# Two layers of latent attention, long convolutions and an expert-choice feed-forward

A Trainium2 kernel in raw Bass, and a series of changes to it. Each change is traced through the code, then its result is given.

The kernel keeps 256 tokens of width 1024 in SBUF as two token tiles `x3[:, t]` and runs two layers over them. The sync engine streams weights into `ring` and `region`, the tensor engine forms products in eight PSUM banks, the scalar engine applies activations and copies, and the vector engine does most of the remaining elementwise work. In each layer, attention and a spectral convolution are merged and projected back into `x3`; a router then picks 32 tokens for each of 16 experts, handled in four groups of four. The expert gate slabs alternate between `wg_a[0]` and `wg_a[1]`, each with its own load semaphore, and the remaining weights are reloaded as they are used up. All order between engines comes from explicit semaphores, most of whose awaited counts grow by a fixed amount per layer, group or expert.

## The inputs

The reference program's inputs, by name, type and shape:

~~~text
x: float32 [1, 256, 1024]
norm1_w: float32 [2, 1024]
w_in: float32 [2, 1024, 5792]
q_a_norm_w: float32 [2, 384]
w_q_b: float32 [2, 384, 1536]
kv_a_norm_w: float32 [2, 256]
w_kv_b: float32 [2, 256, 2048]
q_norm_w: float32 [2, 96]
k_norm_w: float32 [2, 96]
short_conv_w: float32 [2, 3, 3072]
short_conv_b: float32 [2, 3072]
filt_w1: float32 [2, 33, 64]
filt_b1: float32 [2, 64]
filt_freq1: float32 [2, 64]
filt_w2: float32 [2, 64, 64]
filt_b2: float32 [2, 64]
filt_freq2: float32 [2, 64]
filt_w3: float32 [2, 64, 2048]
filt_skip: float32 [2, 2, 1024]
w_attn_branch: float32 [2, 1024, 1024]
w_hyena_branch: float32 [2, 1024, 1024]
w_out: float32 [2, 1024, 1024]
norm2_w: float32 [2, 1024]
router_w: float32 [2, 1024, 16]
expert_w_gate: float32 [2, 16, 1024, 1408]
expert_w_up: float32 [2, 16, 1024, 1408]
expert_w_down: float32 [2, 16, 1408, 1024]
~~~

## The kernel

This version passes the check below. Parts that the changes do not touch are left out, as marked.

~~~python
from contextlib import ExitStack
import concourse.bass as bass
from concourse import mybir
F32 = mybir.dt.float32
ALU = mybir.AluOpType
ACT = mybir.ActivationFunctionType
AX = mybir.AxisListType
ds = bass.ds
P = 128
D, S, DEPTH = 1024, 256, 2
SB, DB = S // P, D // P
NH, NOPE, ROPE, VD = 16, 64, 32, 64
QK = NOPE + ROPE
HALF = ROPE // 2
QR, KVR = 384, 256
LAT = QR + ROPE + KVR
QB, KVB = QR // P, KVR // P
E, FF = 16, 1408
CAP = 2 * S // E
GROUP = P // CAP
NG = E // GROUP
CT = P // CAP
FB = 3
FT = FB * P
NF_TILES = FF // P
TILES = [[FB * j + b for j in range(CT) if FB * j + b < NF_TILES] for b in range(FB)]
QW = [min(FT, FF - FT * j) for j in range(CT)]
ROWS_LAST = CAP * len(TILES[FB - 1])
NF = 384
HW = 512
WARM = 5
EPS = 1e-6
FREE = 1
X_FREE = 3
UNIT = DB * 512
NU, RING, RING_UNITS = 17, 5, 14
SLOT_AT = (0, 4096, 9856, 13952, 18176)
SLOT = DB * FF
M1AT = 8192
M2AT = M1AT + DB * LAT
IA = DB + 1
UP_TAIL = 5
A_COLS = IA * FF
GBU = 2 * SLOT - A_COLS
SPARE = 3584
REGION = 12 * 1024 + SPARE + DB * S + 3072
SCR = NF_TILES * D + A_COLS - REGION
def unit_slot(n):
    return (n + 4) % RING
def uT_block(b):
    return b // 4 % 3 * DB + b // 12 * 4 + b % 4
UNITS_IN_SLOT = [sum(unit_slot(n) == s for n in range(RING_UNITS)) for s in range(RING)]
C_ID = 0
C_COS = P
C_SIN = C_COS + SB * HALF
C_IOTA = C_SIN + SB * HALF
C_ONES = C_IOTA + P
C_EPS = C_ONES + 1
C_SUM = C_EPS + 1
C_F = C_SUM + E
C_IF = C_F + NF
C_FEAT = C_IF + 4 * P
C_TRI = C_FEAT + S
C_N = C_TRI + P
NK = NF // 4
KSC = QR + KVR
TWO_PI = 6.283185307179586
TWO_PI_PARTS = (6.28125, 0.0019350051879882812, 3.0199159795074593e-07)
ROUND = 12582912.0
PI_BELOW = 3.1415925
V_N1, V_QA, V_KVA = 0, DB, DB + QB
V_CW = V_KVA + KVB
V_CB = V_CW + 3 * 24
V_SKIP = V_CB + 24
V_FB1 = V_SKIP + 16
V_N = V_FB1 + 4
W_N2, W_RT = 0, DB
EP = 32
W_N = DB + DB * EP
def build(nc, x, vecs, fvecs, qkw_in, consts_in, decay_in, w_lat, w_q_b, units_in,
          filt12, filt3, w_ga, w_gbu, w_down, w_down_last, out):
    with ExitStack() as ctx:
        def sb(name, cols):
            return ctx.enter_context(nc.sbuf_tensor(name, [P, cols], F32))
        def sem(name):
            return ctx.enter_context(nc.semaphore(name))
        ring = sb("ring", 2 * SLOT)
        region = sb("region", REGION + 24 * S)
        R = region[:, 0:12 * 1024]
        aT_t = region[:, 12 * 1024 + SPARE:12 * 1024 + SPARE + DB * S]
        W = region[:, 12 * 1024 + SPARE + DB * S:12 * 1024 + SPARE + DB * S + 3072]
# ... lines 92 to 100 left out
        ps_t = ctx.enter_context(nc.psum_tensor("ps", [P, 8, 512], F32))
        def bank(b, n=512, off=0, rows=P, row0=0):
            return ps_t[row0:row0 + rows, b, off:off + n]
        ident = cst[:, C_ID:C_ID + P]
# ... lines 105 to 141 left out
        gsel = uT_t[:, SCR + 2048:SCR + 2304].rearrange("p (b c) -> p b c", b=SB)
        gselT = uT_t[:, SCR + 2304:SCR + 2560]
        sil = uT_t[:, SCR + 2560:SCR + 2560 + FT]
        hid_e = sil
        pick = uT_t[:, SCR + 2560 + FT:SCR + 2816 + FT].rearrange("p (b c) -> p b c", b=SB)
        hT = late[:, 0:FT]
        lgT = o_sb[:, 3 * S:4 * S]
        work = o_sb[0:E, S:2 * S]
        picked = o_sb[:, 2 * S:2 * S + SB * E]
        top8 = late[0:E, FT:FT + 8]
        aff = late[:, FT + 16:FT + 16 + SB * E].rearrange("p (b e) -> p b e", b=SB)
        pos = late[:, FT + 48:FT + 48 + SB * E].rearrange("p (b e) -> p b e", b=SB)
        ones = cst[:, C_ONES:C_ONES + 1]
# ... lines 155 to 178 left out
        def unit(n):
            if n >= RING_UNITS:
                return R[:, (n - RING_UNITS) * UNIT:(n - RING_UNITS + 1) * UNIT]
            a = SLOT_AT[unit_slot(n)]
            return ring[:, a:a + UNIT]
        def unit8(n):
            return unit(n).rearrange("p (i c) -> p i c", i=DB)
        wkv = unit(0).rearrange("p (i c) -> p i c", i=KVB)
# ... lines 187 to 196 left out
        qkT_psum qkT_act score_psum max_dve exp_act p_dve pT_psum pT_dve pv_psum oT_act
        f3_psum h_dve habs_act habs_pool dft_psum hsum_psum hodd_act spec_dve
        zT_psum z_act zf_psum odd_act b_dve prod_dve yf_dve y_psum post_dve
        gate_psum branch_psum sig_act merged_dve
        wout_psum xmid_dve n2_dve norm2_rms xn2_act xn2T_psum xn2T_dve xn2T_act lgT_psum lgT_dve lg_psum lmax_dve lexp_act
        aff_dve affT_psum left_dve leftT_psum picked_dve rank_psum
        pick_dve xs_psum xs_dve gsel_dve gselT_psum gselT_act gate_h gate_a gate_done up_done sil_act hid_dve hT_psum hT_dve
        o_half_psum o_psum o_act o_dve y2_psum x_dve""".split()
        s = {n: sem(n) for n in names}
        x_in = [sem(f"x_in{t}") for t in range(SB)]
        wlat_in = [sem(f"wlat_in{k}") for k in range(2)]
        wd_in = [sem(f"wd_in{b}") for b in range(3)]
        wga_in = [sem(f"wga_in{i}") for i in range(2)]
# ... lines 210 to 213 left out
        def _(sp):
            for L in range(DEPTH):
# ... lines 216 to 226 left out
                if L == 0:
                    for t in range(SB):
                        sp.dma_start(x3[:, t], x[0, t * P:(t + 1) * P]).then_inc(x_in[t], 16)
                else:
                    sp.wait_ge(s["post_dve"], L * 4 + FREE)
                    sp.dma_start(vec[:, :], vecs[L]).then_inc(s["vec_in"], 16)
                sp.wait_ge(s["up_done"], L * E + FREE)
                for k in range(2):
                    cols = slice(DB * LAT // 2 * k, DB * LAT // 2 * (k + 1))
                    sp.dma_start(ring[:, M1AT + cols.start:M1AT + cols.stop], w_lat[L, :, cols]).then_inc(wlat_in[k], 16)
                sp.dma_start(unit(1), units_in[L, 1]).then_inc(unit_in[unit_slot(1)], 16)
                sp.dma_start(m2, w_q_b[L].rearrange("(i p) c -> p i c", p=P)).then_inc(s["wqb_in"], 16)
                sp.dma_start(unit(0), units_in[L, 0]).then_inc(unit_in[unit_slot(0)], 16)
                sp.dma_start(qkw[:, :], qkw_in[ds(L, 1), :].to_broadcast([P, 2 * QK])).then_inc(s["qkw_in"], 16)
                if L == 0:
                    sp.dma_start(cst[:, C_F:C_N], consts_in[:, C_F:C_N]).then_inc(s["dft_in"], 16)
                sp.wait_ge(s["xs_dve"], L * NG * 2 + FREE)
                sp.dma_start(fvec[:, :], fvecs[L]).then_inc(s["fvec_in"], 16)
                def load_gate_a(e):
                    sp.dma_start(wg_a[e % 2], w_ga[L * E + e]).then_inc(wga_in[e % 2], 16)
                def load_gate_b_up(e):
                    sp.dma_start(wgbu, w_gbu[L * E + e]).then_inc(s["wgbu_in"], 16)
                def load_gate_a_first(cols):
                    sp.dma_start(wg_a[0][:, cols], w_ga[L * E, :, cols]).then_inc(wga_in[0], 16)
                def load_gate_a_second(c0, c1):
                    cols = slice(c0 - NF_TILES * D, c1 - NF_TILES * D)
                    sp.dma_start(region[:, c0:c1], w_ga[L * E + 1, :, cols]).then_inc(wga_in[1], 16)
                def load_gate_a_third(cols, arrived):
                    sp.dma_start(wg_a[0][:, cols], w_ga[L * E + 2, :, cols]).then_inc(arrived, 16)
                def load_gate_a_last(cols, arrived):
                    sp.dma_start(wg_a[1][:, cols], w_ga[L * E + E - 1, :, cols]).then_inc(arrived, 16)
                def load_gate_b_up_last(e):
                    for cols, arrived in ((slice(0, (UP_TAIL - 1) * FF), "wgbu_in"), (slice((UP_TAIL - 1) * FF, GBU), "wu_tail_in")):
                        sp.dma_start(wgbu[:, cols], w_gbu[L * E + e, :, cols]).then_inc(s[arrived], 16)
                def load_down(e):
                    sp.dma_start(R[:, 0:NF_TILES * D], w_down[L * E + e]).then_inc(wd_in[0], 16)
                def load_down_block(e, b, arrived):
                    cols = slice(CT * D * b, CT * D * b + len(TILES[b]) * D)
                    sp.dma_start(R[:, cols], w_down[L * E + e, :, cols]).then_inc(arrived, 16)
# ... lines 266 to 271 left out
                for k, (reader, count) in enumerate((("prod_dve", 2), ("prod_dve", 4), ("prod_dve", 4))):
                    sp.wait_ge(s[reader], L * 4 + count)
                    sp.dma_start(unit(RING_UNITS + k), units_in[L, RING_UNITS + k]).then_inc(late_in[k], 16)
                unit_is_used(9)
# ... lines 276 to 278 left out
                unit_is_used(12)
                sp.wait_ge(s["merged_dve"], L * 8 + 3)
                load_gate_b_up(0)
                sp.wait_ge(s["merged_dve"], L * 8 + 6)
                load_gate_a_second(12 * 1024, 12 * 1024 + SPARE)
                unit_is_used(13)
                load_gate_a_first(slice(0, UNIT))
                for b in range(FB):
                    unit_is_used(RING_UNITS + b)
                    load_down_block(0, b, wd_in[0])
                    if b == 0:
                        sp.wait_ge(s["merged_dve"], (L + 1) * 8)
                        load_gate_a_second(REGION - 3072, REGION + 2048)
                load_gate_a_second(NF_TILES * D, 12 * 1024)
                load_gate_a_second(REGION + 2048, REGION + SCR)
                sp.wait_ge(s["lgT_psum"], (L + 1) * SB)
                load_gate_a_second(12 * 1024 + SPARE, REGION - 3072)
                for e in range(1, E):
                    if e == 1:
                        sp.wait_ge(s["gate_h"], L * E + 1)
                        load_gate_a_third(slice(0, 4 * FF), s["wga_third_in"])
                        sp.wait_ge(s["gate_a"], L * E + 1)
                        load_gate_a_third(slice(4 * FF, A_COLS), wga_in[0])
                    elif e < E - 2:
                        sp.wait_ge(s["gate_a"], L * E + e)
                        load_gate_a(e + 1)
                    elif e == E - 1:
                        load_gate_a_last(slice(2 * FF, A_COLS), wga_in[1])
                    sp.wait_ge(s["up_done"], L * E + e + FREE)
                    (load_gate_b_up if e < E - 1 else load_gate_b_up_last)(e)
                    if e == E - 2:
                        sp.wait_ge(s["gate_a"], L * E + e)
                        load_gate_a_last(slice(0, 2 * FF), s["wga_last_in"])
                    sp.wait_ge(s["o_psum"], L * E + e + FREE)
                    if e < E - 1:
                        load_down(e)
                    else:
                        for b, (c0, c1) in enumerate(((0, NF_TILES), (NF_TILES, 2 * NF_TILES - 3), (2 * NF_TILES - 3, 2 * NF_TILES))):
                            cols = slice(c0 * HW, c1 * HW)
                            sp.dma_start(R[:, cols], w_down_last[L, :, cols]).then_inc(wd_in[b], 16)
            for k, (rows, cols) in enumerate(((slice(0, S), slice(0, HW)), (slice(0, P), slice(HW, D)), (slice(P, S), slice(HW, D)))):
                sp.wait_ge(s["x_dve"], DEPTH * E * 4 + X_FREE - 2 + k)
                sp.dma_start(out[0, rows, cols].rearrange("(b p) d -> p b d", p=P),
                             x3[:, rows.start // P:rows.stop // P, cols]).then_inc(s["out_done"], 16)
            sp.wait_ge(s["out_done"], 48)
        @block.gpsimd
# ... lines 325 to 352 left out
        def _(pe):
            mm = nc.tensor.matmul
            tp = nc.tensor.transpose
            def unit_arrived(L, n):
                if n >= RING_UNITS:
                    pe.wait_ge(late_in[n - RING_UNITS], 16 * (L + 1))
                else:
                    pe.wait_ge(unit_in[unit_slot(n)], 16 * (L * UNITS_IN_SLOT[unit_slot(n)] + n // RING + 1))
            for n in ("gate_done", "up_done", "o_psum"):
                pe.sem_inc(s[n], FREE)
            for L in range(DEPTH):
# ... lines 364 to 374 left out
                def xw_arrived(i):
                    if i == 4:
                        pe.wait_ge(s["xw_dve"], L + 1)
                    else:
                        pe.wait_ge(s["xw_act"], 3 * L + (1, 2, None, 3)[i // 2])
# ... lines 380 to 406 left out
                    def rest():
                        half_block(b, 1).then_inc(s["proj_psum"], 1)
                    return rest
                def half_block(b, k):
                    n, j = 1 + b // 4, b % 4
                    for i in range(4 * k, 4 * k + 4):
                        m = mm(bank(b % 2, S), unit8(n)[:, i, j * P:(j + 1) * P], xnT[:, i],
                               start=i == 0, stop=i == DB - 1)
                    return m
# ... lines 416 to 456 left out
                def next_gates():
                    i, g = next(gates)
                    if i % 4 == 0:
                        n = 7 + 2 * (i // 4) + g
                        unit_arrived(L, n)
                    if i >= 2 and g == 0:
                        pe.wait_ge(s["sig_act"], L * 8 + i)
                    gate_product(i, g, bank(7 if i else 2, S, g * S))
                def gate_product(i, g, dst):
                    for k in range(DB):
                        m = mm(dst, unit8(7 + 2 * (i // 4) + g)[:, k, i % 4 * P:(i % 4 + 1) * P], xnT[:, k],
                               start=k == 0, stop=k == DB - 1)
                    if g == 1:
                        m.then_inc(s["gate_psum"], 1)
# ... lines 471 to 526 left out
                def basis(par, f):
                    a = C_F + (2 * par + f) * NK
                    return cst[:, a:a + NK]
                def filter_spectrum(it):
                    pe.wait_ge(s["h_dve"], L * 4 + it + 1)
                    for f in range(2):
                        if it >= 1:
                            pe.wait_ge(s["spec_dve"], L * 12 + 3 * (it - 1) + f + 1)
                        for par in range(2):
                            m = mm(bank(3 + 2 * f + par, rows=NK), basis(par, f), hflt[:, it % 2, par], start=True, stop=True)
                        m.then_inc(s["dft_psum"], 1)
                def filter_sum(it):
                    pe.wait_ge(s["habs_pool"], L * 4 + it + 1)
                    if it == 0:
                        pe.wait_ge(s["sig_act"], L * 8 + 1)
                    else:
                        pe.wait_ge(s["spec_dve"], L * 12 + 3 * it)
                    for j in range(4):
                        m = mm(bank(2, 1, j), habs[:, j * P:(j + 1) * P], ones, start=True, stop=True)
                    m.then_inc(s["hsum_psum"], 1)
                def z_transposed(it):
# ... lines 548 to 552 left out
                    if it >= 2:
                        pe.wait_ge(s["b_dve"], L * 8 + 2 * it)
                        pe.wait_ge(s["post_dve"], L * 4 + it - 1 + FREE)
                    for par in range(2):
                        for j in range(4):
                            m = tp(bank(par, P, j * P), uT[:, 4 * c + j, par::2], ident)
                    m.then_inc(s["zT_psum"], 1)
                def to_spectrum(it):
                    n, c = it // 2, it % 2
                    pe.wait_ge(s["z_act"], L * 4 + max(it + 1, 2))
                    if it == 0:
                        pe.wait_ge(s["spec_dve"], (L + 1) * 12)
# ... lines 565 to 570 left out
                def from_spectrum(it):
                    pe.wait_ge(s["yf_dve"], L * 4 + it + 1)
                    if it >= 1:
                        pe.wait_ge(s["post_dve"], L * 4 + it - 1 + FREE + 1)
                    for j in range(4):
                        for par in range(2):
# ... lines 577 to 582 left out
                def branch(i, g):
                    c, j = i // 4, i % 4
                    n = 11 + 2 * c + g
                    if j == 0:
                        unit_arrived(L, n)
                    if i < 2 and g == 0:
                        pe.wait_ge(s["b_dve"], (L + 1) * 8)
                    elif i < 2:
                        pe.wait_ge(s["post_dve"], (L + 1) * 4 + FREE)
                    elif g == 0:
                        pe.wait_ge(s["merged_dve"], L * 8 + i - 1)
                    for k in range(DB):
                        m = mm(bank(2 * (i % 2) + 1, S, g * S), unit8(n)[:, k, j * P:(j + 1) * P],
                               (uT if g else aT)[:, k], start=k == 0, stop=k == DB - 1)
                    if g == 1:
                        m.then_inc(s["branch_psum"], 1)
# ... lines 599 to 637 left out
                branch(1, 0)
                branch(0, 1)
                branch(1, 1)
                for i in range(2, DB):
                    branch(i, 0)
                    branch(i, 1)
                def w_out(t, c, k0, k1):
                    if t == 0 and k0 == 0:
                        unit_arrived(L, 15 + c)
                    for k in range(k0, k1):
                        if t == 0 and c == 0 and k == DB - 1:
                            pe.wait_ge(s["merged_dve"], (L + 1) * 8)
                        m = mm(bank(4 + 2 * t + c), mT[:, k, t * P:(t + 1) * P], unit8(15 + c)[:, k],
                               start=k == 0, stop=k == DB - 1)
                    if k1 == DB:
                        m.then_inc(s["wout_psum"], 1)
                def x_transposed(t, c):
                    pe.wait_ge(s["xmid_dve"], L * 4 + 2 * t + c + 1)
                    for b in (2 * c, 2 * c + 1):
                        for i in (2 * b, 2 * b + 1):
                            m = tp(bank(b, P, i % 2 * S + t * P), x3[:, t, i * P:(i + 1) * P], ident)
                        m.then_inc(s["xn2T_psum"], 1)
                def logits_by_k(t):
                    for i in range(DB):
                        if i % 4 == 0:
                            pe.wait_ge(s["xn2T_dve"], 4 * L + 2 * t + 1 + i // 4)
                            pe.wait_ge(s["xn2T_act"], 4 * L + 2 * t + 1 + i // 4)
                        m = mm(bank(4, P, t * P, rows=EP, row0=EP * (i % 4)),
                               fvec[:, W_RT + i * EP:W_RT + (i + 1) * EP], aT[:, i, t * P:(t + 1) * P],
                               start=i < 4, stop=i >= 4)
                    m.then_inc(s["lgT_psum"], 1)
                def logits(t):
                    pe.wait_ge(s["lgT_dve"], 2 * L + t + 1)
                    mm(bank(5 + t, E, t * E), lgT[:, t * P:(t + 1) * P], cst[:, C_SUM:C_SUM + E],
                       start=True, stop=True).then_inc(s["lg_psum"], 1)
                pe.wait_ge(s["merged_dve"], L * 8 + 7)
                pe.wait_ge(s["consts_in"], 16)
                w_out(0, 0, 0, DB)
                w_out(0, 1, 0, DB)
                w_out(1, 0, 0, DB)
                x_transposed(0, 0)
                x_transposed(0, 1)
                w_out(1, 1, 0, 3)
                pe.wait_ge(s["fvec_in"], 16 * (L + 1))
                logits_by_k(0)
                x_transposed(1, 0)
                w_out(1, 1, 3, 6)
                logits(0)
                w_out(1, 1, 6, DB)
                x_transposed(1, 1)
                logits_by_k(1)
                logits(1)
                def warm(count):
                    for _ in range(count):
                        mm(bank(0, S), ident, x3[:, 0, 0:S], start=True, stop=True)
                warm(2)
                pe.wait_ge(s["aff_dve"], (L + 1) * SB)
                for t in range(SB):
                    m = tp(bank(6, P, t * P, rows=E), aff[:, t], ident)
                m.then_inc(s["affT_psum"], 1)
                pe.wait_ge(s["consts_in"], 16)
                warm(WARM)
                pe.wait_ge(s["left_dve"], L + 1)
                for t in range(SB):
                    m = tp(bank(7, E, t * E), work[:, t * P:(t + 1) * P], ident[0:E, 0:E])
                m.then_inc(s["leftT_psum"], 1)
                pe.wait_ge(s["dft_in"], 16)
                pe.wait_ge(s["picked_dve"], L + 1)
                tri = cst[:, C_TRI:C_TRI + P]
                mm(bank(6, SB * E, S), tri, picked, start=True, stop=False)
                mm(bank(6, E, S + E), ones.to_broadcast([P, P]), picked[:, 0:E], start=False,
                   stop=True).then_inc(s["rank_psum"], 1)
                def group(g, last):
                    pe.wait_ge(s["pick_dve"], L * NG + g + 1)
                    pe.wait_ge(s["xn2_act"], (L + 1) * SB)
                    pe.wait_ge(s["o_act"], L * E + g * GROUP + FREE)
                    pe.wait_ge(s["o_dve"], L * E + g * GROUP + FREE)
                    for i in range(DB):
                        for t in range(SB):
                            m = mm(bank(i // 4, P, (i % 4) * P), xn2[:, t, i * P:(i + 1) * P], pick[:, t],
                                   start=t == 0, stop=t == SB - 1)
                        if i % 4 == 3:
                            m.then_inc(s["xs_psum"], 1)
                    for q in range(GROUP):
                        e = g * GROUP + q
                        n = L * E + e
                        def product(b, w, i):
                            for j in range(CT):
                                m = mm(bank(b, QW[j], rows=CAP, row0=CAP * j), xs[:, i, q * CAP:(q + 1) * CAP],
                                       w[i][:, j * FT:j * FT + QW[j]], start=i == 0, stop=i == DB - 1)
                            return m
                        if q % 2 == 0:
                            pe.wait_ge(wga_in[0], L * (8 * E + 16) + 32 * g + 16 * (q // 2) + 32)
                        else:
                            pe.wait_ge(wga_in[1], L * (8 * E + 64) + 32 * g + 16 * (q // 2) + 80)
                        if q == 2:
                            pe.wait_ge(s["wga_third_in"], 16 * (L + 1))
                        if last and q == GROUP - 1:
                            pe.wait_ge(s["wga_last_in"], 16 * (L + 1))
                        pe.wait_ge(s["sil_act"], n + FREE)
                        for i in range(DB):
                            if q == 0 and i % 4 == 0:
                                pe.wait_ge(s["xs_dve"], 2 * (L * NG + g) + i // 4 + 1 + FREE)
                            m = product(2, wg[q % 2], i)
                            if i == 3:
                                m.then_inc(s["gate_h"], 1)
                        m.then_inc(s["gate_done"], 1)
                        pe.wait_ge(s["hid_dve"], n + FREE)
                        product(3, wu[q % 2], 0).then_inc(s["gate_a"], 1)
                        pe.wait_ge(s["wgbu_in"], 16 * (L * E + 1 + e))
                        for i in range(1, DB):
                            if last and q == GROUP - 1 and i == UP_TAIL:
                                pe.wait_ge(s["wu_tail_in"], 16 * (L + 1))
                            m = product(3, wu[q % 2], i)
                        m.then_inc(s["up_done"], 1)
                        pe.wait_ge(s["gsel_dve"], n + 1)
                        for t in range(SB):
                            m = tp(bank(4, P, t * P), gsel[:, t], ident)
                        m.then_inc(s["gselT_psum"], 1)
                        pe.wait_ge(s["hid_dve"], n + 1 + FREE)
                        for b in range(FB):
                            r = CAP * len(TILES[b])
                            m = tp(bank(5, r, b * P), hid_e[0:r, b * P:(b + 1) * P], ident[0:r, 0:r])
                        m.then_inc(s["hT_psum"], 1)
                        pe.wait_ge(s["hT_dve"], n + 1)
                        pe.wait_ge(s["o_act"], n + FREE)
                        pe.wait_ge(s["o_dve"], n + FREE)
                        pe.wait_ge(wd_in[0], 16 * (L * (E + FB - 1) + e + FB))
                        if last and q == GROUP - 1:
# ... lines 767 to 775 left out
                        m.then_inc(s["o_psum"], 1)
                        pe.wait_ge(s["gselT_act"], n + 1)
                        for k in range(4):
                            t, c = k // 2, k % 2
                            if k == 0:
                                pe.wait_ge(s["o_act"], n + 1 + FREE)
                            if k == 1:
                                pe.wait_ge(s["o_dve"], n + 1 + FREE)
                            to_tokens(n, k, t, c)
                def to_tokens(n, k, t, c):
                    pe.wait_ge(s["x_dve"], n * 4 + max(k - 1, 0) + X_FREE)
                    mm(bank(6 + k % 2), gselT[:, t * P:(t + 1) * P], o_sb[:, c * 512:(c + 1) * 512],
                       start=True, stop=True).then_inc(s["y2_psum"], 1)
                def last_output(n):
                    def tiles(c, r0, r1):
                        for r in range(r0, r1):
                            b, j = r // CT, r % CT
                            m = mm(bank(c, rows=CAP, row0=CAP * j), hT[:, b * P + CAP * j:b * P + CAP * (j + 1)],
                                   wd_last[:, c, r], start=b == 0,
                                   stop=j >= len(TILES[b + 1]) if b < FB - 1 else True)
                        return m
                    tiles(0, 0, NF_TILES).then_inc(s["o_half_psum"], 1)
                    pe.wait_ge(wd_in[1], 16 * (L + 1))
                    tiles(1, 0, NF_TILES - 3)
                    pe.wait_ge(s["gselT_act"], n + 1)
                    pe.wait_ge(s["o_act"], n + 1 + FREE)
                    for t in range(SB):
                        to_tokens(n, t, t, 0)
                    pe.wait_ge(wd_in[2], 16 * (L + 1))
                    tiles(1, NF_TILES - 3, NF_TILES).then_inc(s["o_psum"], 1)
                    pe.wait_ge(s["o_dve"], n + 1 + FREE)
                    for t in range(SB):
                        to_tokens(n, SB + t, t, 1)
# ... lines 809 to 811 left out
        def _(act):
            af = nc.scalar.activation
            def conv(L, b):
                ch = uT_block(b)
                act.wait_ge(s["proj_psum"], L * 24 + b + 1)
                af(uT[:, ch], bank(b % 2, S), ACT.Identity, bias=vec[:, V_CB + ch:V_CB + ch + 1],
                   scale=vec[:, V_CW + 24 + ch:V_CW + 25 + ch]).then_inc(s["conv_act"], 1)
            def load_sqrt_table():
                af(small[:, 339:340], small[:, 338:339], ACT.Sqrt)
            eps = cst[:, C_EPS:C_EPS + 1]
            act.dma_start(cst[:, 0:C_F], consts_in[:, 0:C_F]).then_inc(s["consts_in"], 16)
            act.dma_start(vec[:, :], vecs[0]).then_inc(s["vec_in"], 16)
            act.wait_ge(s["one_dve"], 1)
            for n in ("sil_act", "o_act"):
                act.sem_inc(s[n], FREE)
            for L in range(DEPTH):
                load_sqrt_table()
                def squares_of_x(t):
                    if L == 0:
                        act.wait_ge(x_in[t], 16)
                    else:
                        act.wait_ge(s["x_dve"], L * E * 4 + X_FREE - 1 + t)
                    af(W[:, t * D:(t + 1) * D], x3[:, t], ACT.Square, accum_out=n1[:, t:t + 1])
# ... lines 835 to 885 left out
                for h in range(NH + 1):
                    if h < NH:
                        act.wait_ge(s["qkT_psum"], L * NH + h + 1)
                        af(qkT[0:QK, h % 2], bank(2, rows=QK), ACT.Copy).then_inc(s["qkT_act"], 1)
                        act.wait_ge(s["max_dve"], L * NH + h + 1)
                        for t in range(SB):
# ... lines 892 to 896 left out
                    if h >= 1 and h % 2 == 0:
                        g = h - 1
                        act.wait_ge(s["pv_psum"], L * (NH // 2) + g // 2 + 1)
                        af(aT[:, g // 2], bank(7, S), ACT.Copy).then_inc(s["oT_act"], 1)
                def sigmoids(i, dst, b):
                    act.wait_ge(s["gate_psum"], L * 8 + i + 1)
                    af(dst, bank(b), ACT.Sigmoid).then_inc(s["sig_act"], 1)
                sigmoids(0, sg[0], 2)
                def abs_h(it):
                    act.wait_ge(s["h_dve"], L * 4 + it + 1)
                    if it >= 1:
                        act.wait_ge(s["hsum_psum"], L * 4 + it)
                    af(habs, W[:, 1024 * (it % 2):1024 * (it % 2 + 1)], ACT.Abs).then_inc(s["habs_act"], 1)
                def z_out(it):
                    act.wait_ge(s["zT_psum"], L * 4 + it + 1)
                    for par in range(2):
                        m = af(z_t[:, it % 2, par], bank(par), ACT.Copy)
                    m.then_inc(s["z_act"], 1)
                def odd_filter(it):
                    n, c = it // 2, it % 2
                    for f in range(2):
                        act.wait_ge(s["dft_psum"], L * 8 + 2 * it + f + 1)
                        af(spec[0:NK, n, 2 + f, c * HW:(c + 1) * HW], bank(4 + 2 * f, rows=NK),
                           ACT.Copy).then_inc(s["hodd_act"], 1)
                def odd_z(it):
                    if it >= 1:
                        act.wait_ge(s["prod_dve"], L * 4 + it)
                    for f in range(2):
                        act.wait_ge(s["zf_psum"], L * 8 + 2 * it + f + 1)
                        af(ab[:, 2 + f], bank(2 * f + 1, rows=NK), ACT.Copy).then_inc(s["odd_act"], 1)
                abs_h(0)
                odd_filter(0)
# ... lines 929 to 949 left out
                def squares(t, c):
                    act.wait_ge(s["xmid_dve"], L * 4 + 2 * t + c + 1)
                    af(xnT_t[:, D + c * HW:D + (c + 1) * HW], x3[:, t, c * HW:(c + 1) * HW], ACT.Square,
                       accum_out=(n2, n2b)[c][:, t:t + 1])
                    act.drain()
                def mean_of_first(t):
                    af(n2[:, 2 + t:3 + t], n2[:, t:t + 1], ACT.Identity, bias=eps, scale=1.0 / D)
                    act.drain()
                def root(t):
                    af(n2[:, 2 + t:3 + t], n2b[:, t:t + 1], ACT.Sqrt, bias=n2[:, 2 + t:3 + t],
                       scale=1.0 / D).then_inc(s["norm2_rms"], 1)
                def scaled_copies(t, b):
                    act.wait_ge(s["xn2T_psum"], L * 8 + 4 * t + b + 1)
                    for i in (2 * b, 2 * b + 1):
                        m = af(aT[:, i, t * P:(t + 1) * P], bank(b, P, (i % 2) * S + t * P), ACT.Copy,
                               scale=fvec[:, W_N2 + i:W_N2 + i + 1])
                    m.then_inc(s["xn2T_act"], 1)
                def normed(t):
                    act.wait_ge(s["n2_dve"], L * SB + t + 1)
                    af(xn2[:, t], x3[:, t], ACT.Copy, scale=n2[:, t:t + 1]).then_inc(s["xn2_act"], 1)
                load_sqrt_table()
                squares(0, 0)
                act.wait_ge(s["fvec_in"], 16 * (L + 1))
                mean_of_first(0)
                squares(0, 1)
# ... lines 975 to 980 left out
                scaled_copies(1, 1)
                squares(1, 1)
                root(1)
                scaled_copies(1, 3)
                for t in range(SB):
                    act.wait_ge(s["lmax_dve"], L * SB + t + 1)
                    af(aff[:, t], bank(5 + t, E, t * E), ACT.Exp, bias=lmax[:, t:t + 1],
                       scale=n2[:, t:t + 1], accum_out=lmax[:, 2 + t:3 + t]).then_inc(s["lexp_act"], 1)
                normed(1)
                def expert(e, last):
                    n = L * E + e
                    act.wait_ge(s["gate_done"], n + 1 + FREE)
                    act.wait_ge(s["hid_dve"], n + FREE)
                    af(sil[:, 0:2 * P], bank(2, 2 * P), ACT.Silu)
                    af(sil[0:ROWS_LAST, 2 * P:FT], bank(2, P, 2 * P, rows=ROWS_LAST),
                       ACT.Silu).then_inc(s["sil_act"], 1)
                    act.wait_ge(s["gselT_psum"], n + 1)
                    af(gselT, bank(4, S), ACT.Copy).then_inc(s["gselT_act"], 1)
                    if last:
                        act.wait_ge(s["o_half_psum"], L + 1)
                    else:
                        act.wait_ge(s["o_psum"], n + 1 + FREE)
                    af(o_sb[:, 0:512], bank(0), ACT.Copy).then_inc(s["o_act"], 1)
                with act.Fori(0, E - 1) as e:
                    expert(e, False)
                expert(E - 1, True)
        @block.vector
        def _(dve):
            tt, ts, stt = nc.vector.tensor_tensor, nc.vector.tensor_scalar, nc.vector.scalar_tensor_tensor
            recip, copy, reduce = nc.vector.reciprocal, nc.vector.tensor_copy, nc.vector.tensor_reduce
            def conv(L, b):
                ch = uT_block(b)
                dve.wait_ge(s["conv_act"], L * 24 + b + 1)
                pb = b % 2
                stt(uT[:, ch, 1:S], bank(pb, S - 1), vec[:, V_CW + ch:V_CW + ch + 1], uT[:, ch, 1:S],
                    ALU.mult, ALU.add)
                dve.drain()
                stt(uT[:, ch, 0:S - 1], bank(pb, S - 1, 1), vec[:, V_CW + 48 + ch:V_CW + 49 + ch],
                    uT[:, ch, 0:S - 1], ALU.mult, ALU.add).then_inc(s["conv_dve"], 1)
            def sine_argument(L, k):
# ... lines 1021 to 1030 left out
                for part in TWO_PI_PARTS:
                    stt(rest, turns, -part, src, ALU.mult, ALU.add)
                    dve.drain()
                    src = rest
                ts(rest, rest, PI_BELOW, -PI_BELOW, ALU.min, ALU.max).then_inc(s["arg_dve"], 1)
            def rope(T, A, B, cos, sin, swap=None):
                tt(A, T, cos, ALU.mult)
                tt(B[:, :, 0], T[:, :, 1], sin, ALU.mult)
                tt(B[:, :, 1], T[:, :, 0], sin, ALU.mult)
                dve.drain()
                tt(T[:, :, 0], A[:, :, 0], B[:, :, 0], ALU.subtract)
                tt(T[:, :, 1], A[:, :, 1], B[:, :, 1], ALU.add)
# ... lines 1043 to 1046 left out
            for L in range(DEPTH):
# ... lines 1048 to 1195 left out
                def sums(it):
                    dve.drain()
                    for f in range(2):
                        dve.wait_ge(s["odd_act"], L * 8 + 2 * it + f + 1)
                        even, odd = bank(2 * f, rows=NK), ab[:, 2 + f]
                        tt(ab[:, f], even, odd, ALU.add)
                        tt(odd, even, odd, ALU.subtract).then_inc(s["b_dve"], 1)
# ... lines 1203 to 1216 left out
                def spectrum(it):
                    dve.drain()
                    if it >= 1:
                        dve.wait_ge(s["y_psum"], L * 8 + 2 * it)
                    for par, op in enumerate((ALU.add, ALU.subtract)):
                        m = tt(yf[:, 2 * par:2 * par + 2], terms[:, 0:2], terms[:, 2:4], op)
                    m.then_inc(s["yf_dve"], 1)
# ... lines 1224 to 1255 left out
                for i in range(DB):
# ... lines 1257 to 1260 left out
                    dve.drain()
                    tt(mT[:, i], gm[:, 0:S], gm[:, S:2 * S], ALU.add).then_inc(s["merged_dve"], 1)
                def x_mid(k):
                    t, c = k // 2, k % 2
                    dve.wait_ge(s["wout_psum"], L * 4 + k + 1)
                    xc = x3[:, t, c * 512:(c + 1) * 512]
                    tt(xc, xc, bank(4 + k), ALU.add).then_inc(s["xmid_dve"], 1)
                def scaled_copies(t, b):
                    dve.wait_ge(s["xn2T_psum"], L * 8 + 4 * t + b + 1)
                    for i in (2 * b, 2 * b + 1):
                        m = ts(aT[:, i, t * P:(t + 1) * P], bank(b, P, (i % 2) * S + t * P),
                               fvec[:, W_N2 + i:W_N2 + i + 1], None, ALU.mult)
                    m.then_inc(s["xn2T_dve"], 1)
                def logits_by_k(t):
                    dve.wait_ge(s["lgT_psum"], L * SB + t + 1)
                    copy(lgT[:, t * P:(t + 1) * P], bank(4, P, t * P)).then_inc(s["lgT_dve"], 1)
                def inverse_norm(t):
                    dve.wait_ge(s["norm2_rms"], L * SB + t + 1)
                    recip(n2[:, t:t + 1], n2[:, 2 + t:3 + t]).then_inc(s["n2_dve"], 1)
                def largest(t):
                    dve.wait_ge(s["lg_psum"], L * SB + t + 1)
                    reduce(lmax[:, t:t + 1], bank(5 + t, E, t * E), AX.X, ALU.max, negate=True)
                    dve.drain()
                    tt(lmax[:, t:t + 1], lmax[:, t:t + 1], n2[:, t:t + 1], ALU.mult).then_inc(s["lmax_dve"], 1)
                def affinities(t):
                    dve.wait_ge(s["lexp_act"], L * SB + t + 1)
                    recip(lmax[:, 2 + t:3 + t], lmax[:, 2 + t:3 + t])
                    dve.drain()
                    ts(aff[:, t], aff[:, t], lmax[:, 2 + t:3 + t], None, ALU.mult).then_inc(s["aff_dve"], 1)
                dve.wait_ge(s["fvec_in"], 16 * (L + 1))
                x_mid(0)
                x_mid(1)
# ... lines 1293 to 1321 left out
                def group(g, last):
                    for t in range(SB):
                        m = tt(pick[:, t].rearrange("p (q c) -> p q c", q=GROUP),
                               cst[:, C_IOTA:C_IOTA + P].rearrange("p (q c) -> p q c", q=GROUP),
                               pos[:, t, ds(g * GROUP, GROUP)].unsqueeze(2).to_broadcast([P, GROUP, CAP]),
                               ALU.is_equal)
                    m.then_inc(s["pick_dve"], 1)
                    for b in range(2):
                        dve.wait_ge(s["xs_psum"], 2 * (L * NG + g) + b + 1)
                        tt(xs[:, 4 * b:4 * b + 4], bank(b).rearrange("p (i c) -> p i c", i=4),
                               fvec[:, W_N2 + 4 * b:W_N2 + 4 * b + 4].unsqueeze(2).to_broadcast([P, 4, P]),
                               ALU.mult).then_inc(s["xs_dve"], 1)
                    for q in range(GROUP):
                        e = g * GROUP + q
                        n = L * E + e
                        for t in range(SB):
                            m = ts(gsel[:, t], cst[:, C_IOTA:C_IOTA + P], pos[:, t, ds(e, 1)],
                                   aff[:, t, ds(e, 1)], ALU.is_equal, ALU.mult)
                        m.then_inc(s["gsel_dve"], 1)
                        dve.wait_ge(s["sil_act"], n + 1 + FREE)
                        dve.wait_ge(s["up_done"], n + 1 + FREE)
                        tt(hid_e[:, 0:2 * P], sil[:, 0:2 * P], bank(3, 2 * P), ALU.mult)
                        tt(hid_e[0:ROWS_LAST, 2 * P:FT], sil[0:ROWS_LAST, 2 * P:FT],
                           bank(3, P, 2 * P, rows=ROWS_LAST), ALU.mult).then_inc(s["hid_dve"], 1)
                        dve.wait_ge(s["hT_psum"], n + 1)
                        copy(hT[:, 0:2 * P + ROWS_LAST], bank(5, 2 * P + ROWS_LAST)).then_inc(s["hT_dve"], 1)
                        for k in range(4):
                            t, c = k // 2, k % 2
                            if last and q == GROUP - 1:
                                t, c = c, t
                            if k == (2 if last and q == GROUP - 1 else 0):
                                dve.wait_ge(s["o_psum"], n + 1 + FREE)
                                copy(o_sb[:, 512:1024], bank(1)).then_inc(s["o_dve"], 1)
                            dve.wait_ge(s["y2_psum"], n * 4 + k + 1)
                            xc = x3[:, t, c * 512:(c + 1) * 512]
# ... lines 1357 to 1397 left out
def kernel(**inputs):
# ... lines 1399 to 1402 left out
    def cols(v):
        return v.reshape(DEPTH, -1, P).transpose(0, 2, 1)
    def k_major(w):
        return w.reshape(DEPTH, -1, P, w.shape[-1]).transpose(0, 2, 1, 3)
    def k_major_experts(w, tiles):
        w = w.reshape(DEPTH * E, -1, P, w.shape[-1])[:, tiles]
        return w.transpose(0, 2, 1, 3).reshape(DEPTH * E, P, -1)
# ... lines 1410 to 1424 left out
    def half(w, c0):
        return w[..., c0:c0 + HW].reshape(DEPTH, P, UNIT)
# ... lines 1427 to 1450 left out
    for name, v in feed.items():
        v = np.ascontiguousarray(v)
        arrays[name + "_dram"] = v
        args.append(nc.dram_tensor(name + "_dram", v.shape, mybir.dt.from_np(v.dtype), kind="ExternalInput").ap())
    args.append(nc.dram_tensor("out_dram", (1, S, D), F32, kind="ExternalOutput").ap())
# ... lines 1456 to 1459 left out
~~~

## The check

Each version is built for the chip and then run in the instruction-level simulator with its race detector on. The run must end, and the outputs must be finite and agree with the reference within bounds. A version can fail by a data race (a PSUM bank conflict among them), a semaphore race, a deadlock, NaN or inf, wrong values, a read of memory that it has not written, or a refusal by the build. The simulator fills memory that was never written with NaN and refuses most reads of bytes that still belong to an earlier tile.

## Change 1, to the kernel above

~~~diff
--- before.py
+++ after.py
@@ -200,7 +200,7 @@
         gate_psum branch_psum sig_act merged_dve
         wout_psum xmid_dve n2_dve norm2_rms xn2_act xn2T_psum xn2T_dve xn2T_act lgT_psum lgT_dve lg_psum lmax_dve lexp_act
         aff_dve affT_psum left_dve leftT_psum picked_dve rank_psum
-        pick_dve xs_psum xs_dve gsel_dve gselT_psum gselT_act gate_h gate_a gate_done up_done sil_act hid_dve hT_psum hT_dve
+        pick_dve xs_psum xs_dve gsel_dve gselT_psum gselT_act gate_rows gate_a gate_done up_done sil_act hid_dve hT_psum hT_dve
         o_half_psum o_psum o_act o_dve y2_psum x_dve""".split()
         s = {n: sem(n) for n in names}
         x_in = [sem(f"x_in{t}") for t in range(SB)]
@@ -240,7 +240,7 @@
                 sp.dma_start(qkw[:, :], qkw_in[ds(L, 1), :].to_broadcast([P, 2 * QK])).then_inc(s["qkw_in"], 16)
                 if L == 0:
                     sp.dma_start(cst[:, C_F:C_N], consts_in[:, C_F:C_N]).then_inc(s["dft_in"], 16)
-                sp.wait_ge(s["xs_dve"], L * NG * 2 + FREE)
+                sp.wait_ge(s["xs_dve"], L * NG * 4 + FREE)
                 sp.dma_start(fvec[:, :], fvecs[L]).then_inc(s["fvec_in"], 16)
                 def load_gate_a(e):
                     sp.dma_start(wg_a[e % 2], w_ga[L * E + e]).then_inc(wga_in[e % 2], 16)
@@ -295,10 +295,11 @@
                 load_gate_a_second(12 * 1024 + SPARE, REGION - 3072)
                 for e in range(1, E):
                     if e == 1:
-                        sp.wait_ge(s["gate_h"], L * E + 1)
-                        load_gate_a_third(slice(0, 4 * FF), s["wga_third_in"])
+                        for k, (r0, r1) in enumerate(((0, 1), (1, 4), (4, 6))):
+                            sp.wait_ge(s["gate_rows"], 3 * L + k + 1)
+                            load_gate_a_third(slice(r0 * FF, r1 * FF), s["wga_third_in"])
                         sp.wait_ge(s["gate_a"], L * E + 1)
-                        load_gate_a_third(slice(4 * FF, A_COLS), wga_in[0])
+                        load_gate_a_third(slice(6 * FF, A_COLS), wga_in[0])
                     elif e < E - 2:
                         sp.wait_ge(s["gate_a"], L * E + e)
                         load_gate_a(e + 1)
@@ -712,12 +713,19 @@
                     pe.wait_ge(s["xn2_act"], (L + 1) * SB)
                     pe.wait_ge(s["o_act"], L * E + g * GROUP + FREE)
                     pe.wait_ge(s["o_dve"], L * E + g * GROUP + FREE)
-                    for i in range(DB):
-                        for t in range(SB):
-                            m = mm(bank(i // 4, P, (i % 4) * P), xn2[:, t, i * P:(i + 1) * P], pick[:, t],
-                                   start=t == 0, stop=t == SB - 1)
-                        if i % 4 == 3:
-                            m.then_inc(s["xs_psum"], 1)
+                    def picked_rows(b):
+                        if b >= 2:
+                            pe.wait_ge(s["xs_dve"], 4 * (L * NG + g) + b - 1 + FREE)
+                        for i in (2 * b, 2 * b + 1):
+                            for t in range(SB):
+                                m = mm(bank(b % 2, P, (i % 2) * P), xn2[:, t, i * P:(i + 1) * P], pick[:, t],
+                                       start=t == 0, stop=t == SB - 1)
+                        m.then_inc(s["xs_psum"], 1)
+                    picked_rows(0)
+                    picked_rows(1)
+                    if g:
+                        picked_rows(2)
+                        picked_rows(3)
                     for q in range(GROUP):
                         e = g * GROUP + q
                         n = L * E + e
@@ -731,16 +739,19 @@
                         else:
                             pe.wait_ge(wga_in[1], L * (8 * E + 64) + 32 * g + 16 * (q // 2) + 80)
                         if q == 2:
-                            pe.wait_ge(s["wga_third_in"], 16 * (L + 1))
+                            pe.wait_ge(s["wga_third_in"], 48 * (L + 1))
                         if last and q == GROUP - 1:
                             pe.wait_ge(s["wga_last_in"], 16 * (L + 1))
                         pe.wait_ge(s["sil_act"], n + FREE)
                         for i in range(DB):
-                            if q == 0 and i % 4 == 0:
-                                pe.wait_ge(s["xs_dve"], 2 * (L * NG + g) + i // 4 + 1 + FREE)
+                            if e == 0 and i == 4:
+                                picked_rows(2)
+                                picked_rows(3)
+                            if q == 0 and i % 2 == 0:
+                                pe.wait_ge(s["xs_dve"], 4 * (L * NG + g) + i // 2 + 1 + FREE)
                             m = product(2, wg[q % 2], i)
-                            if i == 3:
-                                m.then_inc(s["gate_h"], 1)
+                            if e == 0 and i in (0, 3, 5):
+                                m.then_inc(s["gate_rows"], 1)
                         m.then_inc(s["gate_done"], 1)
                         pe.wait_ge(s["hid_dve"], n + FREE)
                         product(3, wu[q % 2], 0).then_inc(s["gate_a"], 1)
@@ -1326,10 +1337,10 @@
                                pos[:, t, ds(g * GROUP, GROUP)].unsqueeze(2).to_broadcast([P, GROUP, CAP]),
                                ALU.is_equal)
                     m.then_inc(s["pick_dve"], 1)
-                    for b in range(2):
-                        dve.wait_ge(s["xs_psum"], 2 * (L * NG + g) + b + 1)
-                        tt(xs[:, 4 * b:4 * b + 4], bank(b).rearrange("p (i c) -> p i c", i=4),
-                               fvec[:, W_N2 + 4 * b:W_N2 + 4 * b + 4].unsqueeze(2).to_broadcast([P, 4, P]),
+                    for b in range(4):
+                        dve.wait_ge(s["xs_psum"], 4 * (L * NG + g) + b + 1)
+                        tt(xs[:, 2 * b:2 * b + 2], bank(b % 2, S).rearrange("p (i c) -> p i c", i=2),
+                               fvec[:, W_N2 + 2 * b:W_N2 + 2 * b + 2].unsqueeze(2).to_broadcast([P, 2, P]),
                                ALU.mult).then_inc(s["xs_dve"], 1)
                     for q in range(GROUP):
                         e = g * GROUP + q
~~~

The change gathers `xs` in four quarters through banks 0 and 1, and loads the third gate slab in smaller pieces behind `gate_rows`. Two things are to be checked: whether `picked_rows(2)` and `picked_rows(3)` overwrite their banks only after the vector engine has read the earlier quarters, and whether each `gate_rows` count implies that the rows of `wg_a[0]` about to be overwritten have been read.

`picked_rows(b)` writes `bank(b % 2, ...)`, so quarters 0 and 2 share bank 0 and quarters 1 and 3 share bank 1. The vector engine takes quarters in order and posts `xs_dve` once for each, four per group. `picked_rows(2)` waits for `4 * (L * NG + g) + 1 + FREE`, the read of quarter 0; `picked_rows(3)` waits for one more, the read of quarter 1. In expert 0 both stand at `i == 4`, where rows 0 to 3 have needed only quarters 0 and 1, so no circle forms. The gate sum stays in bank 2, which a `start` in banks 0 and 1 does not touch.

`gate_rows` rises on the last product of rows 0, 3 and 5, three times a layer, against `3 * L + k + 1`. The Trainium skill's TensorE page states that matmuls complete in program order, so the counts cover rows 0, 0 to 3 and 0 to 5; the loads replace rows 0, 1 to 3 and 4 to 5. Rows 6 to 8 wait for `gate_a`. Three loads post 48, which `q == 2` awaits as `48 * (L + 1)`.

Verdict: it passes the check.

Result: the version passed the check.

## Change 2, to the kernel above

~~~diff
--- before.py
+++ after.py
@@ -732,8 +732,6 @@
                             pe.wait_ge(wga_in[1], L * (8 * E + 64) + 32 * g + 16 * (q // 2) + 80)
                         if q == 2:
                             pe.wait_ge(s["wga_third_in"], 16 * (L + 1))
-                        if last and q == GROUP - 1:
-                            pe.wait_ge(s["wga_last_in"], 16 * (L + 1))
                         pe.wait_ge(s["sil_act"], n + FREE)
                         for i in range(DB):
                             if q == 0 and i % 4 == 0:
~~~

The change removes the tensor engine's wait on `wga_last_in` before the last expert's gate product and leaves the load that signals it in place. Two things are to be checked: whether that product reads columns `0:2 * FF` of `wg_a[1]` only after this load has landed, and whether the next layer's first write to those bytes is ordered after the load.

The sync engine loads columns `0:2 * FF` of `wg_a[1]` on `wga_last_in` at `e == E - 2`, then `slice(2 * FF, A_COLS)` on `wga_in[1]` at `e == E - 1`. In one layer `wga_in[1]` receives five `load_gate_a_second` pieces, odd experts 3 to 13 and this final piece: 80 + 96 + 16 = 192. The last expert, `g` 3 and `q` 3, waits for 96 + 16 + 80 = 192, so all of the final piece is awaited. Both transfers have 128 rows on each side, hence 16 engines each. The Trainium skill's page "DMA: Bandwidth & Descriptors" says an engine's semaphore write lands only after every earlier write of that engine. The 16 increments thus cover columns `0:2 * FF` as well.

By `load_gate_a_second`, those columns are `region` columns 11264 to 14080. In layer 1 the sync engine passes `sp.wait_ge(s["up_done"], L * E + FREE)` at 17 before the weight loads below it, and expert 15 posts the seventeenth after its gate product. The scalar engine's `squares_of_x` waits for `x_dve` counts that follow the last expert's `y2_psum`. Both come after the landed load, as does whatever the vector engine runs after its own wait for the last expert's `up_done`.

Verdict: it passes the check.

Result: the version passed the check.

## Change 3, on top of change 1

~~~diff
--- before.py
+++ after.py
@@ -304,12 +304,10 @@
                         sp.wait_ge(s["gate_a"], L * E + e)
                         load_gate_a(e + 1)
                     elif e == E - 1:
-                        load_gate_a_last(slice(2 * FF, A_COLS), wga_in[1])
+                        sp.wait_ge(s["gate_a"], L * E + e - 1)
+                        load_gate_a(e)
                     sp.wait_ge(s["up_done"], L * E + e + FREE)
                     (load_gate_b_up if e < E - 1 else load_gate_b_up_last)(e)
-                    if e == E - 2:
-                        sp.wait_ge(s["gate_a"], L * E + e)
-                        load_gate_a_last(slice(0, 2 * FF), s["wga_last_in"])
                     sp.wait_ge(s["o_psum"], L * E + e + FREE)
                     if e < E - 1:
                         load_down(e)
@@ -642,62 +640,49 @@
                 for i in range(2, DB):
                     branch(i, 0)
                     branch(i, 1)
-                def w_out(t, c, k0, k1):
-                    if t == 0 and k0 == 0:
-                        unit_arrived(L, 15 + c)
-                    for k in range(k0, k1):
-                        if t == 0 and c == 0 and k == DB - 1:
-                            pe.wait_ge(s["merged_dve"], (L + 1) * 8)
-                        m = mm(bank(4 + 2 * t + c), mT[:, k, t * P:(t + 1) * P], unit8(15 + c)[:, k],
-                               start=k == 0, stop=k == DB - 1)
-                    if k1 == DB:
+                def x_transposed(c):
+                    for t in range(SB):
+                        pe.wait_ge(s["xmid_dve"], L * 4 + 2 * c + t + 1)
+                        for b in (2 * c, 2 * c + 1):
+                            for i in (2 * b, 2 * b + 1):
+                                m = tp(bank(b, P, i % 2 * S + t * P), x3[:, t, i * P:(i + 1) * P], ident)
+                            if t == 1:
+                                m.then_inc(s["xn2T_psum"], 1)
+                pe.wait_ge(s["merged_dve"], L * 8 + 7)
+                for c in range(2):
+                    n = 15 + c
+                    unit_arrived(L, n)
+                    for t in range(SB):
+                        if c and t:
+                            x_transposed(0)
+                        for k in range(DB):
+                            if c == 0 and t == 0 and k == DB - 1:
+                                pe.wait_ge(s["merged_dve"], (L + 1) * 8)
+                            m = mm(bank(4 + 2 * c + t), mT[:, k, t * P:(t + 1) * P], unit8(n)[:, k],
+                                   start=k == 0, stop=k == DB - 1)
                         m.then_inc(s["wout_psum"], 1)
-                def x_transposed(t, c):
-                    pe.wait_ge(s["xmid_dve"], L * 4 + 2 * t + c + 1)
-                    for b in (2 * c, 2 * c + 1):
-                        for i in (2 * b, 2 * b + 1):
-                            m = tp(bank(b, P, i % 2 * S + t * P), x3[:, t, i * P:(i + 1) * P], ident)
-                        m.then_inc(s["xn2T_psum"], 1)
-                def logits_by_k(t):
-                    for i in range(DB):
-                        if i % 4 == 0:
-                            pe.wait_ge(s["xn2T_dve"], 4 * L + 2 * t + 1 + i // 4)
-                            pe.wait_ge(s["xn2T_act"], 4 * L + 2 * t + 1 + i // 4)
-                        m = mm(bank(4, P, t * P, rows=EP, row0=EP * (i % 4)),
-                               fvec[:, W_RT + i * EP:W_RT + (i + 1) * EP], aT[:, i, t * P:(t + 1) * P],
-                               start=i < 4, stop=i >= 4)
-                    m.then_inc(s["lgT_psum"], 1)
-                def logits(t):
-                    pe.wait_ge(s["lgT_dve"], 2 * L + t + 1)
-                    mm(bank(5 + t, E, t * E), lgT[:, t * P:(t + 1) * P], cst[:, C_SUM:C_SUM + E],
-                       start=True, stop=True).then_inc(s["lg_psum"], 1)
-                pe.wait_ge(s["merged_dve"], L * 8 + 7)
+                x_transposed(1)
+                pe.wait_ge(s["fvec_in"], 16 * (L + 1))
+                for i in range(DB):
+                    if i % 4 == 0:
+                        pe.wait_ge(s["xn2T_dve"], 2 * L + 1 + i // 4)
+                        pe.wait_ge(s["xn2T_act"], 2 * L + 1 + i // 4)
+                    m = mm(bank(4, S, rows=EP, row0=EP * (i % 4)), fvec[:, W_RT + i * EP:W_RT + (i + 1) * EP], aT[:, i],
+                           start=i < 4, stop=i >= 4)
+                m.then_inc(s["lgT_psum"], 1)
                 pe.wait_ge(s["consts_in"], 16)
-                w_out(0, 0, 0, DB)
-                w_out(0, 1, 0, DB)
-                w_out(1, 0, 0, DB)
-                x_transposed(0, 0)
-                x_transposed(0, 1)
-                w_out(1, 1, 0, 3)
-                pe.wait_ge(s["fvec_in"], 16 * (L + 1))
-                logits_by_k(0)
-                x_transposed(1, 0)
-                w_out(1, 1, 3, 6)
-                logits(0)
-                w_out(1, 1, 6, DB)
-                x_transposed(1, 1)
-                logits_by_k(1)
-                logits(1)
-                def warm(count):
-                    for _ in range(count):
-                        mm(bank(0, S), ident, x3[:, 0, 0:S], start=True, stop=True)
-                warm(2)
-                pe.wait_ge(s["aff_dve"], (L + 1) * SB)
+                pe.wait_ge(s["lgT_dve"], L + 1)
+                for t in range(SB):
+                    m = mm(bank(5, E, t * E), lgT[:, t * P:(t + 1) * P], cst[:, C_SUM:C_SUM + E], start=True, stop=True)
+                m.then_inc(s["lg_psum"], 1)
+                pe.wait_ge(s["aff_dve"], L + 1)
                 for t in range(SB):
                     m = tp(bank(6, P, t * P, rows=E), aff[:, t], ident)
                 m.then_inc(s["affT_psum"], 1)
                 pe.wait_ge(s["consts_in"], 16)
-                warm(WARM)
+                pe.wait_ge(s["xn2_act"], L + 1)
+                for _ in range(WARM):
+                    mm(bank(0, S), ident, xn2[:, 0, 0:S], start=True, stop=True)
                 pe.wait_ge(s["left_dve"], L + 1)
                 for t in range(SB):
                     m = tp(bank(7, E, t * E), work[:, t * P:(t + 1) * P], ident[0:E, 0:E])
~~~

The change loads the last expert's gate slab in one transfer on `wga_in[1]`, and rewrites the tensor engine's output projection, transposes, logits and warm-up with new banks and counts. Two things are to be checked: whether the counts and banks behind `wout_psum`, `xn2T_psum`, `lgT_psum` and `lg_psum` match those the other engines use, and whether every wait left on `wga_last_in` can be met.

The tensor engine now runs the output products with `c` outside `t`: the first three posts of `wout_psum` are (`t` 0, `c` 0), (`t` 1, `c` 0) and (`t` 0, `c` 1), in banks 4, 5 and 6. `x_mid(k)` keeps `t, c = k // 2, k % 2`, so `x_mid(1)` updates `x3[:, 0, 512:1024]` and `x_mid(2)` updates `x3[:, 1, 0:512]`. After the third post, `x_transposed(0)` with `t` 1 waits for `xmid_dve` at `L * 4 + 2`, the post of `x_mid(1)`, and transposes `x3[:, 1, 0:512]`. `x_mid(2)` waits for `wout_psum` at `L * 4 + 3`, posted before those transposes. The read and the write of these columns are unordered: a data race.

More faults lie behind it. `xn2T_psum` gets four posts a layer against waits up to `L * 8 + 8`, and `lgT_psum` and `lg_psum` one each against `L * SB + 2`. Nothing posts `wga_last_in`, yet the last expert waits for `16 * (L + 1)`. Those waits come later, while `x_mid(2)` itself awaits only the third output product, so the race is met first.

Verdict: it fails with a data race.

Result: the version failed with a data race.

~~~text
RaceCondition: Single-core race (core 0)
WRITE(x) without proper synchronization with prior op READ(x) which is PE instruction #917, but this WRITE is only synchronized with PE instructions through #912.
Prior Instruction I-1581 :  PE Matmult wait:S[xmid_dve]>=2 out=[dt.float32@ps_set+128:[[4096, 128], [1, 128]]] in=[dt.float32@consts_set:[[1618, 128], [1, 128]], dt.float32@x_set+1024:[[2048, 128], [1, 128]]] start_tensor_calc=True stop_tensor_calc=True is_transpose=True tile_size=(128, 128) tile_position=(0, 0) 
Current Instruction I-7976 : DVE TensorTensor wait:S[wout_psum]>=3 out=[dt.float32@x_set+1024:[[2048, 128], [1, 512]]] in=[dt.float32@x_set+1024:[[2048, 128], [1, 512]], dt.float32@ps_set+3072:[[4096, 128], [1, 512]]] op=AluOpType.add  update:S[xmid_dve]++1
~~~
